# A change to a kernel

A Trainium2 kernel in Tile. Each change is traced through the code before it is run; then its result is given, and at the end why.

## The inputs

From the reference program:

~~~python
D_MODEL = 1024
BATCH = 1
SEQ = 2048
DEPTH = 1
DEC_BATCH = 8
DEC_SEQ = 8
PAST_LEN = 16384
PAGE_SIZE = 128
MIX_WIDTH = D_MODEL
SGU_WIDTH = MIX_WIDTH // 2
SGU_GROUPS = 8
SGU_GROUP_DIM = SGU_WIDTH // SGU_GROUPS
SGU_CHUNK = 128
RET_WIDTH = MIX_WIDTH - SGU_WIDTH
RET_HEADS = 4
RET_DK = RET_WIDTH // RET_HEADS
RET_DV = RET_WIDTH // RET_HEADS
RET_CHUNK = 128
ROPE_THETA = 10000.0
PLE_DIM = 256
RMS_EPS = 1e-6
LN_EPS = 1e-5
IN_WIDTH = 3 * SGU_WIDTH + RET_HEADS * (2 * RET_DK + 2 * RET_DV)
kernel_name = "hybrid_sgu_retention_decode_step"
_drawn_inputs = setup_inputs
def setup_inputs(seed: int = 0) -> dict:
    key = jax.random.key(seed)
    ks = jax.random.split(key, 16)
    f32 = jnp.float32
    nrm = lambda k, shape, s: jax.random.normal(k, shape, f32) * s
    return {
        "x_prompt": nrm(ks[0], (BATCH, SEQ, D_MODEL), 1.0),
        "x_sample": nrm(ks[1], (DEC_BATCH, DEC_SEQ, D_MODEL), 1.0),
        "state_ret": nrm(ks[2], (DEPTH, DEC_BATCH, RET_HEADS, RET_DK, RET_DV), 0.5),
        "p_prompt": nrm(ks[3], (DEPTH, BATCH, SEQ, PLE_DIM), 1.0),
        "p_sample": nrm(ks[4], (DEPTH, DEC_BATCH, DEC_SEQ, PLE_DIM), 1.0),
        "w_in": nrm(ks[5], (DEPTH, D_MODEL, IN_WIDTH), D_MODEL ** -0.5),
        "w_out": nrm(ks[6], (DEPTH, MIX_WIDTH, D_MODEL), MIX_WIDTH ** -0.5),
        "norm_pre": 1.0 + nrm(ks[7], (DEPTH, D_MODEL), 0.05),
        "norm_post": 1.0 + nrm(ks[8], (DEPTH, D_MODEL), 0.05),
        "sgu_w": nrm(ks[9], (DEPTH, SGU_GROUPS, SGU_CHUNK, SGU_CHUNK), SGU_CHUNK ** -0.5),
        "sgu_b": 1.0 + nrm(ks[10], (DEPTH, SGU_GROUPS, SGU_CHUNK), 0.1),
        "sgu_ln": 1.0 + nrm(ks[11], (DEPTH, SGU_WIDTH), 0.05),
        "ret_gn": 1.0 + nrm(ks[12], (DEPTH, RET_HEADS * RET_DV), 0.05),
        "w_ple_proj": nrm(ks[13], (DEPTH, PLE_DIM, D_MODEL), PLE_DIM ** -0.5),
        "w_ple_gate": nrm(ks[14], (DEPTH, D_MODEL, D_MODEL), D_MODEL ** -0.5),
    }
def setup_inputs(seed=0):
    import zlib
    import numpy as np
    out = dict(_drawn_inputs(seed))
    spreads = {}
    factors = {}
    for name, (base, spread) in spreads.items():
        noise = np.random.default_rng([zlib.crc32(name.encode()), seed]).standard_normal(out[name].shape)
        drawn = base * np.exp(spread * noise) if base else spread * noise
        out[name] = __import__('jax').numpy.asarray(drawn.astype(out[name].dtype))
    for name, factor in factors.items():
        out[name] = (out[name] * factor).astype(out[name].dtype)
    return out
~~~

## The kernel

This version passes the check below. Parts that the changes do not touch are left out, as marked.

~~~python
import heapq
import math
from contextlib import ExitStack
import numpy as np
import concourse.bacc as bacc
import concourse.bass as bass
import concourse.tile as tile
from concourse import bass_utils, mybir
from concourse._compat import with_exitstack
F32 = mybir.dt.float32
F32R = mybir.dt.float32r
BF16 = mybir.dt.bfloat16
AF = mybir.ActivationFunctionType
ALU = mybir.AluOpType
ENG = mybir.EngineType
P = 128
D = 1024
KD = 8
NT = 16
TS = 64
SB = 8
SL = 8
PAST = 16384
HEADS = 4
DK = 128
G = 8
RMS_EPS = 1e-6
LN_EPS = 1e-5
GELU_C = math.sqrt(2.0 / math.pi)
GELU_A = 0.044715
SAMPLE = NT
GAMMA = [1.0 - 2.0 ** (-5.0 - h) for h in range(HEADS)]
PH_T = 86
PH_S = 98
PH_U = 74
PH_O = 126
LAG_L = 14
LAG_O = 30
LAG_D = 12
LAG_W = 14
WARM = 36
WR = 5
class Stream:
    def __init__(self):
        self.count = 0
        self.live = []
        self.seq = 0
        self.events = []
    def at(self, count, fn):
        self.seq += 1
        heapq.heappush(self.events, (count, self.seq, fn))
    def later(self, lag, fn):
        self.at(self.count + lag, fn)
    def start(self, gen, lag=0):
        self.seq += 1
        item = [self.count + lag, self.seq, gen]
        self.live.append(item)
        return item
    def _step(self, item):
        try:
            lag = next(item[2])
            item[0] = self.count + (lag or 0)
        except StopIteration:
            self.live.remove(item)
    def _due(self):
        while self.events and self.events[0][0] <= self.count:
            heapq.heappop(self.events)[2]()
    def tick(self):
        self.count += 1
        self._due()
        for item in sorted((i for i in self.live if i[0] <= self.count), key=lambda i: (i[0], i[1])):
            self.pe = False
            self._step(item)
            if self.pe:
                break
    def finish(self, item):
        while item in self.live:
            self._step(item)
    def drain(self):
        while self.live or self.events:
            self.tick()
@with_exitstack
def hybrid_step(ctx: ExitStack, tc: tile.TileContext, a: dict):
    nc = tc.nc
    V, S, GP, PE, SY = nc.vector, nc.scalar, nc.gpsimd, nc.tensor, nc.sync
    const = ctx.enter_context(tc.tile_pool(name="const", bufs=1))
    ring = ctx.enter_context(tc.tile_pool(name="ring", bufs=48))
    big = ctx.enter_context(tc.tile_pool(name="big", bufs=10))
    work = ctx.enter_context(tc.tile_pool(name="work", bufs=2))
    ps_main = ctx.enter_context(tc.tile_pool(name="ps_main", bufs=4, space=bass.MemoryType.PSUM))
    ps_side = ctx.enter_context(tc.tile_pool(name="ps_side", bufs=4, space=bass.MemoryType.PSUM))
    dram = ctx.enter_context(tc.tile_pool(name="dram", bufs=1, space=bass.MemoryType.DRAM))
    uid = [0]
    def name(s):
        uid[0] += 1
        return f"{s}_{uid[0]}"
    def wtile(shape, dt=F32):
        return ring.tile(shape, dt, tag="W", name=name("W"))
    def vtile(shape, dt=F32):
        return work.tile(shape, dt, tag="v2", name=name("v2"), bufs=8)
    def xtile(shape, dt=F32):
        return big.tile(shape, dt, tag="X", name=name("X"))
    def t2k(shape, dt=F32):
        return work.tile(shape, dt, tag="t2", name=name("t2"), bufs=10)
    def t1k(shape, dt=F32):
        return work.tile(shape, dt, tag="t1", name=name("t1"), bufs=9)
    def c4k(shape, dt=F32):
        return work.tile(shape, dt, tag="c4", name=name("c4"), bufs=2)
    def tiny(w):
        return work.tile([P, w], F32, tag="tiny", name=name("ti"), bufs=16)
    def zbank():
        return ps_main.tile([P, 512], F32, tag="z", name=name("z"))
    def sbank():
        return ps_side.tile([P, 512], F32, tag="s", name=name("s"))
    f = lambda ap: ap.bitcast(F32)
    specs = dict(npre=[P, KD], mask=[P, HEADS, P], tril=[P, P], cols=[P, 16], sbias=[P, G], sbias_s=[TS, G], mask_s=[TS, TS], maskb=[TS, SB])
    cst = {k: const.tile(s, F32, name="c_" + k) for k, s in specs.items()}
    npre, mask, tril, cols, sbias, sbias_s, mask_s, maskb = (cst[k] for k in specs)
    SY.dma_start(out=npre, in_=a["npre"])
    wk = {False: cols[:, 0:4], True: cols[0:TS, 4:8]}
    epsd = {False: cols[:, 8:12], True: cols[0:TS, 12:16]}
    rsall = const.tile([P, NT + 1, 4], F32, name="rsall")
    nhalf = const.tile([P, 2], F32, name="nhalf")
    GP.memset(nhalf, -0.5)
    zero = const.tile([P, P], BF16, name="zero")
    GP.memset(zero, 0.0)
    warm = const.tile([P, 1], F32, name="warm")
    S.activation(out=warm, in_=nhalf[:, 0:1], func=AF.Tanh)
    mixT = [dram.tile([4 if t < NT else 2, P, KD, 32], F32, name=f"mixT{t}") for t in range(NT + 1)]
    x2T = [dram.tile([4 if t < NT else 2, P, KD, 32], F32, name=f"x2T{t}") for t in range(NT + 1)]
    x2d = [dram.tile([P if t < NT else TS, D], F32, name=f"x2d{t}") for t in range(NT + 1)]
    st = Stream()
    np_ = lambda t: TS if t == SAMPLE else P
    def store(dst, src, q=None):
        st.later(LAG_D, lambda: (q or SY).dma_start(out=dst, in_=src))
    def blocks(tile_, src, n):
        nk = src.shape[1] // P
        out = tile_.rearrange("p (b k r) -> p b k r", b=4, r=32)
        V.transpose(out=out.rearrange("p b k r -> p k b r"), in_=src.rearrange("p (k b r) -> p k b r", b=4, r=32))
        return out
    def scatter(dst, src, n, qu=None):
        def go(q):
            (qu or SY).dma_start(
                out=dst[q].rearrange("(b c) k r -> c b k r", b=4), in_=src[32 * q : 32 * q + 32]
            )
        for q in range(n // 32):
            st.later(LAG_D + 3 * q, lambda q=q: go(q))
    def mm(out, l, r, start, stop):
        st.pe = True
        PE.matmul(out, lhsT=l, rhs=r, start=start, stop=stop)
    def weight_pass(specs):
        table, steps = {}, []
        for spec in specs:
            cell = []
            def load(spec=spec, cell=cell):
                raw = work.tile([P, 512], F32, tag="wr", name=name("wr"), bufs=WR)
                SY.dma_start(out=raw, in_=spec[2])
                cell.append(raw)
            def high(spec=spec, cell=cell):
                raw, sc = cell[0], spec[3]
                hi = wtile([P, 512], F32R)
                if sc is None:
                    S.copy(out=hi, in_=raw)
                else:
                    S.activation(out=hi, in_=raw, func=AF.Copy, scale=sc)
                cell.append(hi)
            def low(spec=spec, cell=cell):
                (raw, hi), sc = cell, spec[3]
                lo = wtile([P, 512], F32R)
                if sc is None:
                    V.tensor_tensor(out=lo, in0=raw, in1=f(hi), op=ALU.subtract)
                else:
                    V.scalar_tensor_tensor(out=lo, in0=raw, scalar=sc, in1=f(hi), op0=ALU.mult, op1=ALU.subtract)
                table[spec[0], spec[1]] = (hi, lo)
                cell.clear()
            steps.append((load, high, low))
        return table, steps
    def fill(steps, counts):
        for (load, high, low), c in zip(steps, counts):
            st.at(c - LAG_W, load)
            st.at(c, high)
            st.at(c + 3, low)
    def in_specs(groups):
        return [(g, k, a["w_in"][g, k], npre[:, k : k + 1]) for g in groups for k in range(KD)]
    def split_cols(raw, t, eng):
        if t == SAMPLE:
            cat = xtile([P, KD, P], F32R)
            hi, lo, ops = cat[:, :, 0:TS], cat[:, :, TS:P], (cat,)
        else:
            hi, lo = ops = xtile([P, KD, P], F32R), xtile([P, KD, P], F32R)
        if len(raw.shape) == 4:
            hi, lo = (o.rearrange("p k (a r) -> p a k r", r=32) for o in (hi, lo))
        S.copy(out=hi, in_=raw)
        yield 5
        eng.tensor_tensor(out=lo, in0=raw, in1=f(hi), op=ALU.subtract)
        return ops
    def load_xT(t):
        raw = xtile([P, KD, TS if t == SAMPLE else P])
        SY.dma_start(out=raw, in_=(a["xsT"] if t == SAMPLE else a["xT"][t]))
        return raw
    def load_tok(t):
        raw = xtile([P, D])
        SY.dma_start(out=raw[0 : np_(t)], in_=(a["xs"] if t == SAMPLE else a["x"][t]))
        return raw
    def main_mms(t, ops, table, g, ks, bank):
        out = []
        n = len(ks)
        for i, k in enumerate(ks):
            first, last = i == 0, i == n - 1
            if t == SAMPLE:
                out.append(lambda k=k, first=first: mm(bank[0], ops[0][0][:, k, :], table[g, k][0], first, False))
                out.append(lambda k=k, last=last: mm(bank[0], ops[0][0][:, k, :], table[g, k][1], False, last))
            else:
                out.append(lambda k=k, first=first: mm(bank[0], ops[0][0][:, k, :], table[g, k][0], first, False))
                out.append(lambda k=k: mm(bank[0], ops[0][0][:, k, :], table[g, k][1], False, False))
                out.append(lambda k=k, last=last: mm(bank[0], ops[0][1][:, k, :], table[g, k][0], False, last))
        return out
    def result_of(t, bank):
        yield 1
        if t != SAMPLE:
            return bank
        c = t2k([TS, 512])
        S.copy(out=c, in_=bank[TS:P, :])
        yield 3
        V.tensor_tensor(out=c, in0=bank[0:TS, :], in1=c, op=ALU.add)
        yield 3
        return c
    def rms_scale(out, ssq, n, scale):
        GP.tensor_scalar(out=out, in0=ssq, scalar1=scale, scalar2=RMS_EPS, op0=ALU.mult, op1=ALU.add)
        GP.tensor_tensor(out=out, in0=out, in1=nhalf[0:n, 0:1], op=ALU.pow)
    sgu = {}
    def sgu_weights():
        raw = xtile([P, G, P])
        SY.dma_start(out=raw, in_=a["sguT"])
        yield 20
        V.tensor_tensor(out=raw, in0=raw, in1=tril.unsqueeze(1).broadcast_to([P, G, P]), op=ALU.mult)
        hi, lo = c4k([P, G, P], F32R), c4k([P, G, P], F32R)
        yield 6
        S.copy(out=hi, in_=raw)
        yield 5
        V.tensor_tensor(out=lo, in0=raw, in1=f(hi), op=ALU.subtract)
        sgu["w"] = (hi, lo)
    def sgu_norm():
        lnw = work.tile([P, 512], F32, tag="lc", name="lnw", bufs=1)
        SY.dma_start(out=lnw, in_=a["sgu_ln"])
        sgu["ln"] = lnw
    def sgu_weights_sample():
        raw = t2k([TS, G, TS])
        SY.dma_start(out=raw, in_=a["sguT_s"])
        yield 16
        V.tensor_tensor(out=raw, in0=raw, in1=mask_s.unsqueeze(1).broadcast_to([TS, G, TS]), op=ALU.mult)
        hi, lo = t2k([TS, G, TS], F32R), t2k([TS, G, TS], F32R)
        yield 3
        S.copy(out=hi, in_=raw)
        yield 3
        V.tensor_tensor(out=lo, in0=raw, in1=f(hi), op=ALU.subtract)
        sgu["ws"] = (hi, lo)
    def gelu(src, t):
        n = np_(t)
        rs = rsall[0:n, t, 0:1]
        g = t2k([P, 512])[0:n]
        S.activation(out=g, in_=src, func=AF.Square, scale=rs)
        yield 4
        V.tensor_scalar(out=g, in0=g, scalar1=GELU_A, scalar2=1.0, op0=ALU.mult, op1=ALU.add)
        V.scalar_tensor_tensor(out=g, in0=src, scalar=rs, in1=g, op0=ALU.mult, op1=ALU.mult)
        yield 5
        S.activation(out=g, in_=g, func=AF.Tanh, scale=GELU_C)
        yield 4
        V.scalar_tensor_tensor(out=g, in0=g, scalar=1.0, in1=src, op0=ALU.add, op1=ALU.mult)
        return g
    sbatch = {}
    su_ = {}
    def s_post(t, part, bank):
        n = np_(t)
        src = yield from result_of(t, bank)
        rsh, s2 = rsall[0:n, t, 1:2], rsall[0:n, t, 2:3]
        b = t // 4
        if part == 0:
            w = yield from gelu(src, t)
            stt = tiny(6)[0:n]
            V.bn_stats(out=stt, in_=w)
            mv = tiny(2)[0:n]
            V.bn_aggr(out=mv, in_=stt)
            yield 5
            fc = tiny(1)[0:n]
            GP.tensor_tensor(out=fc, in0=mv[:, 1:2], in1=rsall[0:n, t, 3:4], op=ALU.add)
            GP.tensor_tensor(out=fc, in0=fc, in1=nhalf[0:n, 0:1], op=ALU.pow)
            yield 6
            V.tensor_scalar(out=w, in0=w, scalar1=mv[:, 0:1], scalar2=fc, op0=ALU.subtract, op1=ALU.mult)
            yield 2
            GP.tensor_tensor(out=w, in0=w, in1=sgu["ln"][0:n], op=ALU.mult)
            yield 7
            if t == SAMPLE:
                store(a["o_sguv"], w)
                hi, lo = t2k([TS, 512], F32R), t2k([TS, 512], F32R)
                S.copy(out=hi, in_=w)
                yield 3
                V.tensor_tensor(out=lo, in0=w, in1=f(hi), op=ALU.subtract)
                sbatch["v", b] = (hi, lo)
            else:
                if t % 4 == 0:
                    sbatch["v", b] = tuple(
                        [[vtile([P, 2, 4, 64], F32R) for _ in range(4)] for _ in range(2)]
                    )
                his, los = sbatch["v", b]
                for q in range(4):
                    o = his[q][:, :, t % 4, :]
                    i = w.rearrange("p (g c) -> p g c", g=G)[:, 2 * q : 2 * q + 2, :]
                    S.copy(out=o, in_=i)
                    yield 1
                    GP.tensor_tensor(out=los[q][:, :, t % 4, :], in0=i, in1=f(o), op=ALU.subtract)
        elif part == 1:
            su_[t] = yield from gelu(src, t)
        else:
            th = t2k([P, 512])[0:n]
            S.activation(out=th, in_=src, func=AF.Tanh, scale=rsh)
            yield 4
            V.scalar_tensor_tensor(out=th, in0=th, scalar=1.0, in1=src, op0=ALU.add, op1=ALU.mult)
            if t == SAMPLE:
                uu = t2k([TS, 512])
            else:
                if t % 2 == 0:
                    sbatch["u", t // 2] = xtile([P, 2, 512])
                uu = sbatch["u", t // 2][:, t % 2, :]
            while t not in su_:
                yield 1
            V.scalar_tensor_tensor(out=uu, in0=su_.pop(t), scalar=s2, in1=th, op0=ALU.mult, op1=ALU.mult)
            if t == SAMPLE:
                st.start(sgu_sample(uu), 40)
            elif t % 4 == 3:
                st.start(sgu_batch(b), 40)
    def sgu_batch(b):
        whi, wlo = sgu["w"]
        vh, vl = sbatch.pop(("v", b))
        us = [sbatch.pop(("u", 2 * b + j)) for j in range(2)]
        for q in range(4):
            ps = sbank().rearrange("p (g t c) -> p g t c", g=2, t=4)
            for j in range(2):
                g = 2 * q + j
                mm(ps[:, j], whi[:, g, :], vh[q][:, j], True, False)
                yield 0
                mm(ps[:, j], whi[:, g, :], vl[q][:, j], False, False)
                yield 0
                mm(ps[:, j], wlo[:, g, :], vh[q][:, j], False, True)
                yield 0
            yield 1
            for j in range(2):
                g = 2 * q + j
                for h in range(2):
                    u = us[h][:, :, 64 * g : 64 * g + 64]
                    V.scalar_tensor_tensor(
                        out=u, in0=ps[:, j, 2 * h : 2 * h + 2, :], scalar=sbias[:, g : g + 1], in1=u,
                        op0=ALU.add, op1=ALU.mult,
                    )
        for h in range(2):
            yield 2
            for i in range(2):
                bt = blocks(t2k([P, 512]), us[h][:, i, :], P)
                scatter(mixT[4 * b + 2 * h + i][:, :, 0:4, :], bt, P)
                yield 2
    def sgu_sample(uu):
        whi, wlo = sgu["ws"]
        vh, vl = sbatch.pop(("v", SAMPLE // 4))
        ps = sbank()
        for g in range(G):
            c = slice(64 * g, 64 * g + 64)
            mm(ps[0:TS, c], whi[:, g, :], vh[:, c], True, False)
            mm(ps[0:TS, c], whi[:, g, :], vl[:, c], False, False)
            mm(ps[0:TS, c], wlo[:, g, :], vh[:, c], False, True)
            yield 0
        yield 1
        for g in range(G):
            c = slice(64 * g, 64 * g + 64)
            V.scalar_tensor_tensor(
                out=uu[:, c], in0=ps[0:TS, c], scalar=sbias_s[:, g : g + 1], in1=uu[:, c], op0=ALU.add, op1=ALU.mult
            )
        scatter(mixT[SAMPLE][:, :, 0:4, :], blocks(t2k([TS, 512]), uu, TS), TS)
    def rms_of_x(t, tok):
        n = np_(t)
        junk = xtile([P, D])[0:n]
        acc = tiny(1)[0:n]
        S.activation(out=junk, in_=tok[0:n], func=AF.Square, accum_out=acc)
        yield 6
        r = rsall[0:n, t, 0:1]
        GP.tensor_scalar(out=acc, in0=acc, scalar1=1.0 / D, scalar2=RMS_EPS, op0=ALU.mult, op1=ALU.add)
        GP.tensor_tensor(out=r, in0=acc, in1=nhalf[0:n, 0:1], op=ALU.pow)
        GP.tensor_scalar(out=rsall[0:n, t, 3:4], in0=acc, scalar1=4.0 * LN_EPS, scalar2=None, op0=ALU.mult)
        GP.tensor_scalar(out=rsall[0:n, t, 1:2], in0=r, scalar1=0.5, scalar2=None, op0=ALU.mult)
        GP.tensor_tensor(out=rsall[0:n, t, 2:3], in0=rsall[0:n, t, 1:2], in1=rsall[0:n, t, 1:2], op=ALU.mult)
    ret = {}
    def r_qk(t, pr, bank):
        base = st.count - 24
# ... lines 393 to 398 left out
        t1, t2 = t2k([P, 4, 2, 64])[0:n], t2k([P, 4, 2, 64])[0:n]
        cosb = cs[0:n, 0:64].unsqueeze(1).broadcast_to([n, 8, 64])
        sinb = cs[0:n, 64:128].unsqueeze(1).broadcast_to([n, 8, 64])
        V.scalar_tensor_tensor(out=t1.rearrange("p x y c -> p (x y) c"), in0=v8, scalar=rs, in1=cosb, op0=ALU.mult, op1=ALU.mult)
        V.scalar_tensor_tensor(out=t2.rearrange("p x y c -> p (x y) c"), in0=v8, scalar=rs, in1=sinb, op0=ALU.mult, op1=ALU.mult)
        yield 6
        qk = t2k([P, 4, 2, 64])[0:n]
        GP.tensor_tensor(out=qk[:, :, 0, :], in0=t1[:, :, 0, :], in1=t2[:, :, 1, :], op=ALU.subtract)
        GP.tensor_tensor(out=qk[:, :, 1, :], in0=t1[:, :, 1, :], in1=t2[:, :, 0, :], op=ALU.add)
        qk = qk.rearrange("p x y c -> p x (y c)")
        w = wk[smp][:, 2 * pr : 2 * pr + 2].unsqueeze(2).broadcast_to([n, 2, P])
        GP.tensor_tensor(out=qk[:, 2:4, :], in0=qk[:, 2:4, :], in1=w, op=ALU.mult)
# ... lines 411 to 413 left out
        qkT = dram.tile([n // 32, P, 4, 32], F32, tag=f"qkT{n}", name=name("qkT"), bufs=4)
        scatter(qkT, bt, n)
        yield max(0, base + PH_T - LAG_L - st.count)
        raw = t2k([P, n // 32, 4, 32])
        SY.dma_start(out=raw, in_=qkT.rearrange("a p k r -> p a k r"))
        yield LAG_L
        T = t2k([P, 4, n])
        S.copy(out=T.rearrange("p k (a r) -> p a k r", r=32), in_=raw)
        ret["T", t] = (T, st.count + 3)
    def r_vg(t, pr, bank):
        n = np_(t)
        base = st.count - 48
# ... lines 426 to 428 left out
        S.activation(out=v.rearrange("p h e -> p (h e)"), in_=src[:, 0:256], func=AF.Copy, scale=rs)
        g = t1k([P, 256])[0:n]
        S.activation(out=g, in_=src[:, 256:512], func=AF.Tanh, scale=rsh)
        yield 4
        V.scalar_tensor_tensor(out=g, in0=g, scalar=1.0, in1=src[:, 256:512], op0=ALU.add, op1=ALU.mult)
        yield 2
        GP.tensor_tensor(out=g, in0=g, in1=ret["gn"][0:n, 256 * pr : 256 * pr + 256], op=ALU.mult)
        yield max(0, base + PH_U - st.count)
        yield from (r_sample if t == SAMPLE else r_tile)(t, pr, v, g)
    def r_scores(t, msk):
        n = np_(t)
        while ("T", t) not in ret or st.count < ret["T", t][1]:
            yield 2
        T = ret["T", t][0]
        ps = sbank()[0:n, 0 : 2 * n].rearrange("p (h c) -> p h c", h=2)
        for h in range(2):
            mm(ps[:, h, :], T[:, 2 + h, :], T[:, h, :], True, True)
            yield 0
        yield 1
        s = t1k([P, 2, n])[0:n]
        V.tensor_tensor(out=s, in0=ps, in1=msk, op=ALU.mult)
        ret["S", t] = s
    def r_norm(t, pr, ps, g):
        n = np_(t)
        smp = t == SAMPLE
        yield 1
        stt = tiny(12).rearrange("p (h s) -> p h s", h=2)[0:n]
        mv = tiny(4).rearrange("p (h s) -> p h s", h=2)[0:n]
        for h in range(2):
            V.bn_stats(out=stt[:, h, :], in_=ps[:, h, :])
        for h in range(2):
            V.bn_aggr(out=mv[:, h, :], in_=stt[:, h, :])
        yield 3
        hs = slice(2 * pr, 2 * pr + 2)
        fc = tiny(2)[0:n]
        GP.tensor_tensor(out=fc, in0=mv[:, :, 1], in1=epsd[smp][:, hs], op=ALU.add)
        GP.tensor_tensor(out=fc, in0=fc, in1=nhalf[0:n], op=ALU.pow)
        GP.tensor_scalar(out=fc, in0=fc, scalar1=rsall[0:n, t, 1:2], scalar2=None, op0=ALU.mult)
        yield 6
        o = t1k([P, 2, P])[0:n]
        for h in range(2):
            V.tensor_scalar(
                out=o[:, h, :], in0=ps[:, h, :], scalar1=mv[:, h, 0:1], scalar2=fc[:, h : h + 1],
                op0=ALU.subtract, op1=ALU.mult,
            )
        yield 3
        GP.tensor_tensor(out=o, in0=o, in1=g.rearrange("p (h e) -> p h e", h=2), op=ALU.mult)
        yield 4
        bt = blocks(t1k([P, 256])[0:n], o.rearrange("p h e -> p (h e)"), n)
        scatter(mixT[t][:, :, 4 + 2 * pr : 6 + 2 * pr, :], bt, n)
    def r_tile(t, pr, v, g):
        base = st.count - PH_U
        qk = ret.pop(("k", t))
        pu = sbank()[:, 0:256].rearrange("p (h e) -> p h e", h=2)
# ... lines 483 to 490 left out
        else:
            for h in range(2):
                V.scalar_tensor_tensor(
                    out=new[:, h, :], in0=old[:, h, :], scalar=GAMMA[2 * pr + h] ** P, in1=pu[:, h, :],
                    op0=ALU.mult, op1=ALU.add,
                )
        if t == NT - 1:
# ... lines 498 to 501 left out
        else:
            ret["st"] = new
        yield max(0, base + PH_S - st.count)
        yield from r_scores(t, mask[:, 2 * pr : 2 * pr + 2, :])
        T = ret.pop(("T", t))[0]
        yield max(0, base + PH_O - st.count)
        s = ret.pop(("S", t))
        po = sbank()[:, 0:256].rearrange("p (h e) -> p h e", h=2)
        for h in range(2):
            if t > 0:
                mm(po[:, h, :], T[:, h, :], old[:, h, :], True, False)
                yield 0
            mm(po[:, h, :], s[:, h, :], v[:, h, :], t == 0, True)
            yield 0
        yield from r_norm(t, pr, po, g)
    def r_sample_state(pr):
        for h in range(2):
            sts = []
            for q in range(2):
                s = wtile([P, 4, P])
                SY.dma_start(out=s, in_=a["state"][2 * pr + h, q])
                yield 20
                S.mul(out=s, in_=s, mul=GAMMA[2 * pr + h] ** SL)
                sts.append(s)
            z = wtile([P, 512])
            GP.memset(z, 0.0)
            yield 4
            ret["sst", h] = (sts, z)
    def r_sample(t, pr, v, g):
        yield from r_scores(t, mask_s.unsqueeze(1).broadcast_to([TS, 2, TS]))
        T, qk = ret.pop(("T", t))[0], ret.pop(("k", t))
        for h in range(2):
            z = ret["sst", h][1]
            V.tensor_copy(
                out=z[:, 0:504].rearrange("p (b q) -> p b q", q=72)[:, :, 0:SL],
                in_=T[:, h, 0:56].rearrange("p (b r) -> p b r", r=SL),
            )
            V.tensor_copy(out=z[:, 504:512], in_=T[:, h, 56:64])
            yield 4
        yield LAG_O
        s = ret.pop(("S", t))
        po = sbank()[0:TS, 0:256].rearrange("p (h e) -> p h e", h=2)
        for h in range(2):
            mm(po[:, h, :], s[:, h, :], v[:, h, :], True, False)
            yield 0
            sts, z = ret["sst", h]
            for b in range(SB):
                mm(po[:, h, :], z[:, 64 * b : 64 * b + 64], sts[b // 4][:, b % 4, :], False, b == SB - 1)
                yield 0
        yield from r_norm(t, pr, po, g)
        def by_batch(h, q):
            z = wtile([P, 4, P])[0:TS]
            GP.tensor_tensor(
                out=z,
                in0=v[:, h, :].unsqueeze(1).broadcast_to([TS, 4, P]),
                in1=maskb[:, 4 * q : 4 * q + 4].unsqueeze(2).broadcast_to([TS, 4, P]),
                op=ALU.mult,
            )
            return z.rearrange("p b e -> p (b e)")
        todo = [(h, q) for h in range(2) for q in range(2)]
        vz = {}
        for i in todo:
            vz[i] = by_batch(*i)
            yield 8
        for h, q in todo:
            pu = sbank()
            mm(pu, qk[:, 2 + h, :], vz.pop((h, q)), True, True)
            yield 1
            sts = ret["sst", h][0][q]
            flat = sts.rearrange("p b e -> p (b e)")
            V.tensor_tensor(out=flat, in0=pu, in1=flat, op=ALU.add)
            store(a["o_sts"][2 * pr + h, q], sts)
            yield 10
    class Unit:
        def __init__(self, kind, tiles, tables, pr=None):
            self.kind, self.tiles, self.tab, self.pr = kind, tiles, tables, pr
            self.raw, self.ops = {}, {}
            self.first = False
        def load(self):
            for t in self.tiles:
                if self.kind in ("S", "R"):
                    self.raw[t] = load_xT(t)
                    if self.kind == "R":
                        if t == SAMPLE:
                            st.start(r_sample_state(self.pr))
                        cs = work.tile([P, P], F32, tag="cs", name=name("cs"), bufs=3)
                        SY.dma_start(out=cs[0 : np_(t)], in_=a["cs"][t, 0 : np_(t)])
                        ret["cs", t] = cs
                    else:
                        self.raw["tok", t] = load_tok(t)
                else:
                    src = mixT if self.kind == "C1" else x2T
                    raw = xtile([P, np_(t) // 32, KD, 32])
                    SY.dma_start(out=raw, in_=src[t].rearrange("a p k r -> p a k r"))
                    self.raw[t] = raw
                    if self.kind == "C2":
                        p = t1k([P, 2, P])[:, :, 0 : np_(t)]
                        SY.dma_start(out=p, in_=(a["psT"] if t == SAMPLE else a["pT"][t]))
                        self.raw["p", t] = p
        def prep(self):
            for t in self.tiles:
# ... lines 603 to 609 left out
                else:
                    if self.kind == "C2":
                        p = self.raw["p", t]
                        if t == SAMPLE:
                            pc = t1k([P, 2, P], F32R)
                            S.copy(out=pc[:, :, 0:TS], in_=p)
                            yield 2
                            V.tensor_tensor(out=pc[:, :, TS:P], in0=p, in1=f(pc[:, :, 0:TS]), op=ALU.subtract)
                            self.ops["p", t] = (pc,)
                        else:
                            ph, pl = t1k([P, 2, P], F32R), t1k([P, 2, P], F32R)
                            S.copy(out=ph, in_=p)
                            yield 2
                            V.tensor_tensor(out=pl, in0=p, in1=f(ph), op=ALU.subtract)
                            self.ops["p", t] = (ph, pl)
                    self.ops[t] = yield from split_cols(self.raw.pop(t), t, V)
        def begin(self):
            t = self.tiles[0]
            if self.kind == "C1":
                self.raw["tok", t] = load_tok(t)
            elif self.kind == "C2":
                x2 = xtile([P, D])[0 : np_(t)]
                SY.dma_start(out=x2, in_=x2d[t])
                self.raw["x2", t] = x2
        def main(self):
            kind, seq = self.kind, []
            def group(t, ops, g, ks, post):
                bank = [None]
                mms = main_mms(t, ops, self.tab, g, ks, bank)
                first = mms[0]
                def begin():
                    bank[0] = zbank()
                    first()
                out = [(c, None) for c in [begin] + mms[1:]]
                out[-1] = (out[-1][0], lambda: st.start(post(bank[0])))
                return out
            opsof = lambda key: _Lazy(self.ops, key)
            if kind == "S":
                for part in range(3):
                    per = [
                        group(t, opsof(t), part, range(KD), lambda b, t=t, part=part: s_post(t, part, b))
                        for t in self.tiles
                    ]
                    if len(per) == 1:
                        seq += per[0]
                    else:
                        for k in range(KD):
                            for p in per:
                                seq += p[3 * k : 3 * k + 3]
            elif kind == "R":
                t, pr = self.tiles[0], self.pr
                seq += group(t, opsof(t), 3 + 2 * pr, range(KD), lambda b: r_qk(t, pr, b))
                seq += group(t, opsof(t), 4 + 2 * pr, range(KD), lambda b: r_vg(t, pr, b))
            elif kind == "C1":
                t = self.tiles[0]
                n = np_(t)
                acc = {}
                def post(g, bank):
                    src = (yield from result_of(t, bank))[0:n]
                    if g == 0:
                        acc["a"] = tiny(2)[0:n]
                    acc[g] = src
                    junk = t2k([P, 512])[0:n]
                    S.activation(out=junk, in_=src, func=AF.Square, accum_out=acc["a"][:, g : g + 1])
                    if g == 1:
                        yield 5
                        r = tiny(1)[0:n]
                        GP.tensor_tensor(out=r, in0=acc["a"][:, 0:1], in1=acc["a"][:, 1:2], op=ALU.add)
                        rms_scale(r, r, n, 1.0 / D)
                        yield 6
                        x2 = self.raw["tok", t][0:n]
                        for j in range(2):
                            c = slice(512 * j, 512 * j + 512)
                            w = t2k([P, 512])[0:n]
                            V.scalar_tensor_tensor(
                                out=w, in0=acc[j], scalar=r, in1=ret["npost"][0:n, c], op0=ALU.mult, op1=ALU.mult
                            )
                            yield 3
                            GP.tensor_tensor(out=x2[:, c], in0=x2[:, c], in1=w, op=ALU.add)
                        store(x2d[t], x2, S)
                        yield 12
                        bt = blocks(c4k([P, D])[0:n], x2, n)
                        scatter(x2T[t], bt, n, S)
                for g in range(2):
                    seq += group(t, opsof(t), g, range(KD), lambda b, g=g: post(g, b))
            else:
                t = self.tiles[0]
                n = np_(t)
                th = {}
                def post_gate(g, bank):
                    src = (yield from result_of(t, bank))[0:n]
                    w = t2k([P, 512])[0:n]
                    S.activation(out=w, in_=src, func=AF.Tanh, scale=0.5)
                    th[g] = w
                def post_ple(g, bank):
                    src = (yield from result_of(t, bank))[0:n]
                    while g not in th:
                        yield 1
                    yield 1
                    x2 = self.raw["x2", t]
                    c = slice(512 * g, 512 * g + 512)
                    V.scalar_tensor_tensor(out=th[g], in0=th[g], scalar=1.0, in1=src, op0=ALU.add, op1=ALU.mult)
                    V.scalar_tensor_tensor(out=x2[:, c], in0=th[g], scalar=0.5, in1=x2[:, c], op0=ALU.mult, op1=ALU.add)
                    store((a["o_ys"] if t == SAMPLE else a["o_y"][t])[:, c], x2[:, c])
# ... lines 714 to 718 left out
        def __init__(self, d, k):
            self.d, self.k = d, k
        def __getitem__(self, i):
            return self.d[self.k] if i == 0 else None
    order = list(range(8)) + [SAMPLE] + list(range(8, NT))
    tabS, fillS = weight_pass(in_specs([1, 0, 2]))
    class Remap:
        def __getitem__(self, gk):
            return tabS[[1, 0, 2][gk[0]], gk[1]]
    tabR, stepsR = [], []
    for pr in range(2):
# ... lines 730 to 744 left out
    def length(u):
        if u.first:
            return 144
        full = u.tiles[0] != SAMPLE
        return {"S": 72 if full else 48, "R": 48 if full else 32, "C1": 48 if full else 32, "C2": 60 if full else 40}[u.kind]
# ... lines 750 to 753 left out
    with tc.manual_schedule(engines={ENG.PE, ENG.SP, ENG.Activation, ENG.DVE, ENG.Pool}):
        idle = sbank()
        for _ in range(WARM):
            PE.matmul(idle[:, 0:P], lhsT=zero, rhs=zero, start=True, stop=True)
        u0 = units[0]
        for t in u0.tiles:
            u0.raw[t] = xtile([P, KD, P])
            u0.ops[t] = (xtile([P, KD, P], F32R), xtile([P, KD, P], F32R))
        def x_load(t, q):
            s = slice(2 * q, 2 * q + 2)
            SY.dma_start(out=u0.raw[t][:, s, :], in_=a["xT"][t, :, s, :])
        def x_split(t, q):
            s = slice(2 * q, 2 * q + 2)
            hi, lo = u0.ops[t]
            S.copy(out=hi[:, s, :], in_=u0.raw[t][:, s, :])
            GP.tensor_tensor(out=lo[:, s, :], in0=u0.raw[t][:, s, :], in1=f(hi[:, s, :]), op=ALU.subtract)
        for q in range(4):
            for j in range(2):
                x_load(u0.tiles[j], q)
                fillS[2 * q + j][0]()
                x_split(u0.tiles[j], q)
                fillS[2 * q + j][1]()
                fillS[2 * q + j][2]()
        def first_rms(t):
            tok = load_tok(t)
            st.start(rms_of_x(t, tok), 10)
        for j in range(16):
            st.at(6 * j, fillS[8 + j][0])
            st.at(6 * j + 14, fillS[8 + j][1])
            st.at(6 * j + 17, fillS[8 + j][2])
        st.at(14, lambda: first_rms(0))
        st.at(26, lambda: first_rms(1))
        st.at(36, sgu_norm)
        for j, key in enumerate(list(specs)[1:]):
            st.at(44 + 4 * j, lambda key=key: SY.dma_start(out=cst[key], in_=a[key]))
        st.start(sgu_weights(), 96)
        first8 = lambda u2: [begin[u2] + 12 * j for j in range(8)]
        fill(stepsR[0], [begin[unitsS[-1]] + 8 + 4 * j for j in range(8)] + [begin[unitsS[-1]] + 40 + 5 * j for j in range(8)])
        for steps, us in ((stepsR[1], unitsR[0]), (stepsC1, unitsR[1])):
            fill(steps, first8(us[-3]) + [begin[us[-1]] + 6 + 6 * j for j in range(8)])
        fill(stepsC2, [begin[unitsC1[-7]] + 40 * j for j in range(8)] + [begin[unitsC1[-1]] + c for c in (8, 14, *range(20, 68, 6), 70, 76)])
        for i, u in enumerate(units):
            if i + 2 < len(units):
                if i == 0:
                    st.at(60, units[1].load)
                    st.at(110, units[2].load)
                else:
                    units[i + 2].load()
            nxt = None
            if i + 1 < len(units):
                nxt = st.start(units[i + 1].prep(), 90 if i == 0 else 0)
            if u is unitsR[0][0]:
                ret["gn"] = work.tile([P, 512], F32, tag="lc", name="gnw", bufs=1)
                SY.dma_start(out=ret["gn"], in_=a["ret_gn"])
            if u is unitsC1[0]:
                ret["npost"] = c4k([P, D])
# ... lines 810 to 820 left out
def host_layout(x_prompt, x_sample, state_ret, p_prompt, p_sample, w_in, w_out, norm_pre, norm_post,
                sgu_w, sgu_b, sgu_ln, ret_gn, w_ple_proj, w_ple_gate):
    c = np.ascontiguousarray
    A = lambda v: np.asarray(v)
    x = A(x_prompt)[0].reshape(NT, P, D)
    xs = A(x_sample).reshape(TS, D)
    arr = {}
# ... lines 828 to 833 left out
    for pr in range(2):
# ... lines 835 to 841 left out
    rep = lambda v: c(np.tile(A(v)[0][None], (P, 1)))
# ... lines 843 to 845 left out
    arr["sguT_s"] = c(np.tile(sw[:, :SL, :SL].transpose(2, 0, 1), (SB, 1, SB)))
    sb = A(sgu_b)[0]
    arr["sbias"] = c(sb.T)
    arr["sbias_s"] = c(np.tile(sb[:, :SL].T, (SB, 1)))
    s0 = A(state_ret)[0]
    arr["state"] = c(s0.reshape(2, 4, HEADS, DK, DK).transpose(2, 0, 3, 1, 4))
    arr["pT"] = c(A(p_prompt)[0, 0].reshape(NT, P, 2, P).transpose(0, 3, 2, 1))
    arr["psT"] = c(A(p_sample)[0].reshape(TS, 2, P).transpose(2, 1, 0))
    return arr
def constants():
    arr = {}
    ex = -np.arange(64, dtype=np.float32) / np.float32(64)
    inv = (10000.0 ** ex.astype(np.float64)).astype(np.float32)
    cs = np.zeros((NT + 1, P, P), np.float32)
    for t in range(NT + 1):
        pos = np.arange(P) + P * t if t < NT else PAST + np.arange(P) % SL
        ang = (pos.astype(np.float32)[:, None] * inv[None]).astype(np.float64)
        cs[t, :, 0:64], cs[t, :, 64:128] = np.cos(ang), np.sin(ang)
    arr["cs"] = cs
    j = np.arange(P)
    gam = np.array(GAMMA)
    tril = (j[:, None] <= j[None, :]).astype(np.float32)
    arr["tril"] = tril
    arr["mask"] = (tril[:, None, :] * gam[None, :, None] ** -P).astype(np.float32)
    s = np.arange(TS)
    same = s[:, None] // SL == s[None, :] // SL
    arr["mask_s"] = (same & (s[:, None] <= s[None, :])).astype(np.float32)
    arr["maskb"] = (s[:, None] // SL == np.arange(SB)[None]).astype(np.float32)
    cols = np.zeros((P, 16), np.float64)
    for o, (idx, cl, more) in enumerate(((j, P, P), (j % SL, SL, 0))):
        cols[:, 4 * o : 4 * o + 4] = gam[None] ** (more + cl - 1.0 - idx[:, None]) * DK ** -0.5
        cols[:, 8 + 4 * o : 12 + 4 * o] = LN_EPS / gam[None] ** (2.0 * (idx[:, None] - cl + 1.0))
    arr["cols"] = cols.astype(np.float32)
    return arr
OUTS = {
    "o_y": (NT, P, D),
    "o_ys": (TS, D),
    "o_stp": (DK, HEADS, DK),
    "o_sts": (HEADS, 2, DK, 4, DK),
    "o_sguv": (TS, 512),
}
def kernel(**inputs):
    arrays = host_layout(**inputs)
    arrays.update(constants())
    nc = bacc.Bacc("TRN2", target_bir_lowering=False, num_devices=1)
    aps = {}
    for k, v in arrays.items():
        aps[k] = nc.dram_tensor(k, v.shape, mybir.dt.from_np(v.dtype), kind="ExternalInput").ap()
    for k, shp in OUTS.items():
        aps[k] = nc.dram_tensor(k, shp, F32, kind="ExternalOutput").ap()
    with tile.TileContext(nc) as tc:
        hybrid_step(tc, aps)
    if not nc.is_finalized():
# ... lines 899 to 904 left out
    sts = np.asarray(out["o_sts"]).transpose(1, 3, 0, 2, 4).reshape(SB, HEADS, DK, DK)[None]
# ... lines 906 to 908 left out
~~~

## The check

Each version is built for the chip and then run in the instruction-level simulator with its race detector on. The run must end, and the outputs must be finite and agree with the reference within bounds. A version can fail by a data race, a semaphore race, a deadlock, NaN or inf, wrong values, a read of memory that it has not written, or a refusal by the build. The simulator fills memory that was never written with NaN and refuses most reads of bytes that still belong to an earlier tile. Tile gives a tile its slot at its first write; tiles of one tag take their slots in the order in which the code first writes them, while other ready work may be reordered; a deadlock over slots is found when the kernel is built.

## Change 1, to the kernel above

~~~diff
--- before.py
+++ after.py
@@ -30,16 +30,15 @@
 GELU_A = 0.044715
 SAMPLE = NT
 GAMMA = [1.0 - 2.0 ** (-5.0 - h) for h in range(HEADS)]
-PH_T = 86
-PH_S = 98
+PH_T = 98
+PH_S = 108
 PH_U = 74
-PH_O = 126
+PH_O = 132
 LAG_L = 14
 LAG_O = 30
 LAG_D = 12
 LAG_W = 14
 WARM = 36
-WR = 5
 class Stream:
     def __init__(self):
         self.count = 0
@@ -84,7 +83,7 @@
     nc = tc.nc
     V, S, GP, PE, SY = nc.vector, nc.scalar, nc.gpsimd, nc.tensor, nc.sync
     const = ctx.enter_context(tc.tile_pool(name="const", bufs=1))
-    ring = ctx.enter_context(tc.tile_pool(name="ring", bufs=48))
+    ring = ctx.enter_context(tc.tile_pool(name="ring", bufs=52))
     big = ctx.enter_context(tc.tile_pool(name="big", bufs=10))
     work = ctx.enter_context(tc.tile_pool(name="work", bufs=2))
     ps_main = ctx.enter_context(tc.tile_pool(name="ps_main", bufs=4, space=bass.MemoryType.PSUM))
@@ -103,7 +102,7 @@
     def t2k(shape, dt=F32):
         return work.tile(shape, dt, tag="t2", name=name("t2"), bufs=10)
     def t1k(shape, dt=F32):
-        return work.tile(shape, dt, tag="t1", name=name("t1"), bufs=9)
+        return work.tile(shape, dt, tag="t1", name=name("t1"), bufs=11)
     def c4k(shape, dt=F32):
         return work.tile(shape, dt, tag="c4", name=name("c4"), bufs=2)
     def tiny(w):
@@ -113,7 +112,7 @@
     def sbank():
         return ps_side.tile([P, 512], F32, tag="s", name=name("s"))
     f = lambda ap: ap.bitcast(F32)
-    specs = dict(npre=[P, KD], mask=[P, HEADS, P], tril=[P, P], cols=[P, 16], sbias=[P, G], sbias_s=[TS, G], mask_s=[TS, TS], maskb=[TS, SB])
+    specs = dict(npre=[P, KD], mask=[P, HEADS, P], tril=[P, P], cols=[P, 16], sbias=[P, G], sbias_s=[TS, G], mask_s=[TS, TS], maskb=[P, SB])
     cst = {k: const.tile(s, F32, name="c_" + k) for k, s in specs.items()}
     npre, mask, tril, cols, sbias, sbias_s, mask_s, maskb = (cst[k] for k in specs)
     SY.dma_start(out=npre, in_=a["npre"])
@@ -153,7 +152,7 @@
         for spec in specs:
             cell = []
             def load(spec=spec, cell=cell):
-                raw = work.tile([P, 512], F32, tag="wr", name=name("wr"), bufs=WR)
+                raw = wtile([P, 512])
                 SY.dma_start(out=raw, in_=spec[2])
                 cell.append(raw)
             def high(spec=spec, cell=cell):
@@ -249,12 +248,7 @@
         SY.dma_start(out=raw, in_=a["sguT_s"])
         yield 16
         V.tensor_tensor(out=raw, in0=raw, in1=mask_s.unsqueeze(1).broadcast_to([TS, G, TS]), op=ALU.mult)
-        hi, lo = t2k([TS, G, TS], F32R), t2k([TS, G, TS], F32R)
-        yield 3
-        S.copy(out=hi, in_=raw)
-        yield 3
-        V.tensor_tensor(out=lo, in0=raw, in1=f(hi), op=ALU.subtract)
-        sgu["ws"] = (hi, lo)
+        sgu["ws"] = raw
     def gelu(src, t):
         n = np_(t)
         rs = rsall[0:n, t, 0:1]
@@ -292,11 +286,7 @@
             yield 7
             if t == SAMPLE:
                 store(a["o_sguv"], w)
-                hi, lo = t2k([TS, 512], F32R), t2k([TS, 512], F32R)
-                S.copy(out=hi, in_=w)
-                yield 3
-                V.tensor_tensor(out=lo, in0=w, in1=f(hi), op=ALU.subtract)
-                sbatch["v", b] = (hi, lo)
+                sbatch["v", b] = w
             else:
                 if t % 4 == 0:
                     sbatch["v", b] = tuple(
@@ -359,14 +349,11 @@
                 scatter(mixT[4 * b + 2 * h + i][:, :, 0:4, :], bt, P)
                 yield 2
     def sgu_sample(uu):
-        whi, wlo = sgu["ws"]
-        vh, vl = sbatch.pop(("v", SAMPLE // 4))
+        v = sbatch.pop(("v", SAMPLE // 4))
         ps = sbank()
         for g in range(G):
             c = slice(64 * g, 64 * g + 64)
-            mm(ps[0:TS, c], whi[:, g, :], vh[:, c], True, False)
-            mm(ps[0:TS, c], whi[:, g, :], vl[:, c], False, False)
-            mm(ps[0:TS, c], wlo[:, g, :], vh[:, c], False, True)
+            mm(ps[0:TS, c], sgu["ws"][:, g, :], v[:, c], True, True)
             yield 0
         yield 1
         for g in range(G):
@@ -515,57 +502,99 @@
             yield 0
         yield from r_norm(t, pr, po, g)
     def r_sample_state(pr):
+        ret["maskq"] = wtile([P, SB, TS])
+        SY.dma_start(out=ret["maskq"], in_=a["maskq"])
         for h in range(2):
-            sts = []
+            sts, split = [], []
             for q in range(2):
                 s = wtile([P, 4, P])
                 SY.dma_start(out=s, in_=a["state"][2 * pr + h, q])
                 yield 20
                 S.mul(out=s, in_=s, mul=GAMMA[2 * pr + h] ** SL)
                 sts.append(s)
-            z = wtile([P, 512])
-            GP.memset(z, 0.0)
+                for j in range(2):
+                    c = wtile([P, 2, 2, P], F32R)
+                    i = s[:, 2 * j : 2 * j + 2, :]
+                    S.copy(out=c[:, :, 0, :], in_=i)
+                    yield 3
+                    V.tensor_tensor(out=c[:, :, 1, :], in0=i, in1=f(c[:, :, 0, :]), op=ALU.subtract)
+                    split.append(c)
             yield 4
-            ret["sst", h] = (sts, z)
+            ret["sst", h] = (sts, split)
+    def masked_queries(qs):
+        out = []
+        for q in range(2):
+            z = wtile([P, 4, 2, TS], F32R)
+            for i in range(2):
+                GP.tensor_tensor(
+                    out=z[:, :, i, :],
+                    in0=f(qs[:, i, :]).unsqueeze(1).broadcast_to([P, 4, TS]),
+                    in1=ret["maskq"][:, 4 * q : 4 * q + 4, :],
+                    op=ALU.mult,
+                )
+            out.append(z)
+            yield 4
+        return out
     def r_sample(t, pr, v, g):
         yield from r_scores(t, mask_s.unsqueeze(1).broadcast_to([TS, 2, TS]))
         T, qk = ret.pop(("T", t))[0], ret.pop(("k", t))
+        zs = []
         for h in range(2):
-            z = ret["sst", h][1]
-            V.tensor_copy(
-                out=z[:, 0:504].rearrange("p (b q) -> p b q", q=72)[:, :, 0:SL],
-                in_=T[:, h, 0:56].rearrange("p (b r) -> p b r", r=SL),
-            )
-            V.tensor_copy(out=z[:, 504:512], in_=T[:, h, 56:64])
-            yield 4
+            qs = wtile([P, 2, TS], F32R)
+            S.copy(out=qs[:, 0, :], in_=T[:, h, :])
+            yield 2
+            V.tensor_tensor(out=qs[:, 1, :], in0=T[:, h, :], in1=f(qs[:, 0, :]), op=ALU.subtract)
+            zs.append((yield from masked_queries(qs)))
         yield LAG_O
         s = ret.pop(("S", t))
-        po = sbank()[0:TS, 0:256].rearrange("p (h e) -> p h e", h=2)
+        po = sbank().rearrange("p (h s e) -> p h s e", h=2, s=2)
         for h in range(2):
-            mm(po[:, h, :], s[:, h, :], v[:, h, :], True, False)
-            yield 0
-            sts, z = ret["sst", h]
+            split = ret["sst", h][1]
             for b in range(SB):
-                mm(po[:, h, :], z[:, 64 * b : 64 * b + 64], sts[b // 4][:, b % 4, :], False, b == SB - 1)
+                z = zs[h][b // 4][:, b % 4].rearrange("p s r -> p (s r)")
+                mm(po[:, h], z, split[b // 2][:, b % 2], b == 0, b == SB - 1)
                 yield 0
-        yield from r_norm(t, pr, po, g)
-        def by_batch(h, q):
-            z = wtile([P, 4, P])[0:TS]
+                if b == 0:
+                    mm(po[0:TS, h, 0, :], s[:, h, :], v[:, h, :], False, False)
+                    yield 0
+        yield 1
+        o = t2k([TS, 2, 2, P])
+        S.copy(out=o, in_=po[TS:P])
+        yield 3
+        V.tensor_tensor(out=o, in0=po[0:TS], in1=o, op=ALU.add)
+        V.tensor_tensor(out=o[:, :, 0, :], in0=o[:, :, 0, :], in1=o[:, :, 1, :], op=ALU.add)
+        yield from r_norm(t, pr, o[:, :, 0, :], g)
+        kc, vc = wtile([P, 2, P], F32R), wtile([P, 4, P], F32R)
+        k = qk[:, 2:4, :]
+        S.copy(out=kc[0:TS], in_=k)
+        S.copy(out=vc[0:TS, 0:2, :], in_=v)
+        S.copy(out=vc[TS:P, 0:2, :], in_=v)
+        yield 6
+        V.tensor_tensor(out=kc[TS:P], in0=k, in1=f(kc[0:TS]), op=ALU.subtract)
+        V.tensor_tensor(out=vc[0:TS, 2:4, :], in0=v, in1=f(vc[0:TS, 0:2, :]), op=ALU.subtract)
+        yield 4
+        def by_batch(n, i, q):
+            z = wtile([P, 4, P], F32R)[0:n]
             GP.tensor_tensor(
                 out=z,
-                in0=v[:, h, :].unsqueeze(1).broadcast_to([TS, 4, P]),
-                in1=maskb[:, 4 * q : 4 * q + 4].unsqueeze(2).broadcast_to([TS, 4, P]),
+                in0=f(vc[0:n, i, :]).unsqueeze(1).broadcast_to([n, 4, P]),
+                in1=maskb[0:n, 4 * q : 4 * q + 4].unsqueeze(2).broadcast_to([n, 4, P]),
                 op=ALU.mult,
             )
             return z.rearrange("p b e -> p (b e)")
         todo = [(h, q) for h in range(2) for q in range(2)]
         vz = {}
-        for i in todo:
-            vz[i] = by_batch(*i)
-            yield 8
+        for h, q in todo:
+            vz[h, q] = []
+            for n, i in ((P, h), (TS, 2 + h)):
+                vz[h, q].append(by_batch(n, i, q))
+                yield 8
         for h, q in todo:
             pu = sbank()
-            mm(pu, qk[:, 2 + h, :], vz.pop((h, q)), True, True)
+            zh, zl = vz.pop((h, q))
+            mm(pu, kc[:, h, :], zh, True, False)
+            yield 0
+            mm(pu, kc[0:TS, h, :], zl, False, True)
             yield 1
             sts = ret["sst", h][0][q]
             flat = sts.rearrange("p b e -> p (b e)")
@@ -633,12 +662,12 @@
                 self.raw["x2", t] = x2
         def main(self):
             kind, seq = self.kind, []
-            def group(t, ops, g, ks, post):
+            def group(t, ops, g, ks, post, new_bank=zbank):
                 bank = [None]
                 mms = main_mms(t, ops, self.tab, g, ks, bank)
                 first = mms[0]
                 def begin():
-                    bank[0] = zbank()
+                    bank[0] = new_bank()
                     first()
                 out = [(c, None) for c in [begin] + mms[1:]]
                 out[-1] = (out[-1][0], lambda: st.start(post(bank[0])))
@@ -647,7 +676,8 @@
             if kind == "S":
                 for part in range(3):
                     per = [
-                        group(t, opsof(t), part, range(KD), lambda b, t=t, part=part: s_post(t, part, b))
+                        group(t, opsof(t), part, range(KD), lambda b, t=t, part=part: s_post(t, part, b),
+                              sbank if self.first and part == 1 else zbank)
                         for t in self.tiles
                     ]
                     if len(per) == 1:
@@ -778,9 +808,9 @@
             tok = load_tok(t)
             st.start(rms_of_x(t, tok), 10)
         for j in range(16):
-            st.at(6 * j, fillS[8 + j][0])
-            st.at(6 * j + 14, fillS[8 + j][1])
-            st.at(6 * j + 17, fillS[8 + j][2])
+            st.at(5 * j, fillS[8 + j][0])
+            st.at(5 * j + 14, fillS[8 + j][1])
+            st.at(5 * j + 17, fillS[8 + j][2])
         st.at(14, lambda: first_rms(0))
         st.at(26, lambda: first_rms(1))
         st.at(36, sgu_norm)
@@ -870,7 +900,8 @@
     s = np.arange(TS)
     same = s[:, None] // SL == s[None, :] // SL
     arr["mask_s"] = (same & (s[:, None] <= s[None, :])).astype(np.float32)
-    arr["maskb"] = (s[:, None] // SL == np.arange(SB)[None]).astype(np.float32)
+    arr["maskb"] = (j[:, None] % TS // SL == np.arange(SB)[None]).astype(np.float32)
+    arr["maskq"] = np.ascontiguousarray(np.broadcast_to(arr["maskb"].T[None, :, 0:TS], (P, SB, TS)))
     cols = np.zeros((P, 16), np.float64)
     for o, (idx, cl, more) in enumerate(((j, P, P), (j % SL, SL, 0))):
         cols[:, 4 * o : 4 * o + 4] = gam[None] ** (more + cl - 1.0 - idx[:, None]) * DK ** -0.5
~~~

### Trace

1. Hunks in order.
- PH_T 86→98, PH_S 98→108, PH_O 126→132; `WR` goes.
- Tag W gets 52 slots instead of 48, and t1 gets 11 instead of 9. Const `maskb` becomes [P, SB].
- Raw weight tiles move from tag wr to tag W.
- The SGU sample path drops its hi/lo splits and uses plain F32 operands.
- `r_sample_state` loads `maskq` and splits each state into `c` tiles. `masked_queries` builds z tiles.
- `r_sample` uses a full bank `po[P,2,2,P]`, sums its quarters, and builds kc, vc and eight masked value tiles.
- `group` takes `new_bank`; the first S unit's part 1 uses tag s.
- The first fills run at 5*j. The host makes `maskb` for 128 rows and adds `maskq`.

2. SBUF bytes per partition. Ring: +4 × 2 KiB. Tag wr: −5 × 2 KiB. t1: +2 × 1 KiB. The sum is 0. New W tiles: maskq 8·64, c 2·2·128, z 4·2·64 and vc 4·128 are each 512 fp32 = 2 KiB; qs and kc are smaller. No slot grows.

3. Do W slots run out in the first unit? tabS holds 24 specs, 48 tiles. Spec 23 (j=15) loads at 75, high at 89, low at 92. At 75 the highs through j=12 and lows through j=11 exist: 21 + 20 + 4 raws = 45. At 92: 24 + 23 + 1 raw, then the new low, 49. The limit is 52.

4. S to R handover. Loads come at `c - LAG_W`, that is begin−6, −2, +2, +6. Live: 49, 50, 51. Part 0 of the last S unit frees two tiles every three matmuls from +3 on, so +6 stands near 48 and the count falls from there. The second eight load from +26, after 16 tiles are free. R to R1 has 32 + 16 = 48, then raws at −8, −2 and +4, again about 50. C2 has 20 counts in its fill and the same shape. These slots wait only on readers written earlier.

5. W during the sample's R unit, with 32 weight tiles taken (two groups of eight k, hi and lo). State: maskq 1, s 4, c 8 = 13. Then per head one qs and two z: 2 + 4. Everything at once gives 32 + 13 + 6 = 51, and the first qs is already dead by then. After the `po` matmuls z and c die, and maskq is already dead; s 4, kc, vc and eight masked tiles make 46.

6. Does that tail meet the next fill? With the sample beginning at 0, r_sample starts its scores near 94, `po` near 148, the masked tiles near 196 to 260, and the final loop near 260 to 310. `first8(us[-3])` loads from 32 + 5·48 − 14 = 258. Then 46 plus a raw or two; each pass of the loop frees two masked tiles and one state in about 12 counts, while the fill adds two tiles per 12. It stays below 52.

7. Tag t1. Sample v and g now live to about 196 and 182, s to about 158. Tile 8 begins at 32, tile 9 at 80, tile 10 at 128. Near 157: sample 3, tile 8 v, g, s = 3, tile 9 v, g = 2, total 8. The tag of `new` is in the omitted part of r_tile. If it is t1, three more states make 11, exactly the limit. Around 181 to 192 the same count gives 10 or 11. So even the worse reading fits, though with no spare slot.

8. t2 and qkT: raw lives 84 to 98, T 98 to about 134, qk 30 to 74, period 48. A few overlap, far from 10. The sample path gives back the hi/lo tiles and adds one `o`. qkT is written near 53 to 62 and read at 84, with four buffers.

9. First uses. `table[g,k]` is looked up when the matmul lambda runs: part 1 spec j is low at 5j+17, used from 48+6j; j=7 gives 52 against 90. Part 2 ends at 92, and its matmuls begin at 96. `ret["sst",1]` is stored about 112 counts after a load two units (96 counts) ahead, so near 16; it is first needed after 148, once head 0's matmuls are written. `ret["maskq"]` is loaded before it.

10. `po` algebra. `split[b // 2][:, b % 2]` is [P,2,P]: splits are appended as 2q+j and hold batches 4q+2j and the next, so the index is right. z is [P,128]: columns 0–63 high query, 64–127 low. Output rows 0–63 hold qhi·Shi and qhi·Slo, rows 64–127 the qlo terms. `o` adds the lower half to the upper, then s=1 to s=0: the complete product.

11. Do accumulation bits break? b=0 starts with 128 rows and 256 columns, so all bits of head 0 are set. The score matmul into `po[0:TS, h, 0, :]` has start False and adds. Head 1's start clears the whole bank's bits but, by the Trainium skill's PSUM page, not the data, and head 0 has had its last matmul. The stop at b=7 covers all of `po[:, h]`. Closed.

12. Was every byte written? kc rows 0–63 come from ScalarE, 64–127 from `out=kc[TS:P]`. vc columns 0:2 are written on both halves, columns 2:4 on rows 0–63 only. `by_batch(TS, 2 + h, q)` reads rows 0–63 only. zh has 128 rows, matching kc: khi·vhi + klo·vhi; zl adds khi·vlo. `maskb` uses `j % TS // SL`, correct for both halves, and `j` is defined above it.

13. Operand rules. For kc[TS:P] both SBUF inputs start at partition 0, only the output at 64, so the skill's VectorE condition on two inputs in different quadrants is not met. GpSimd reads qs, vc and the masks, all SBUF. `o` takes one PSUM input. F32R operands are written by engines as F32R tiles. r_norm reads `o[:, :, 0, :]`, [64,2,128], as its indexing expects.

14. SGU sample: lhsT [64,64] and v [64,64] in F32, each a closed start/stop group on its own 64 columns; later starts leave earlier data. `w` is held by the name in sbatch until read, and the store only reads it. F32 costs no accuracy.

15. `sbank if self.first and part == 1`: two tag s banks beside `idle`, which has no reader. The first sgu_batch waits for tile 3. Four banks suffice.

16. Left-out lines (r_qk, r_vg, r_tile, main) cannot be checked. No fault was found. The riskiest access is the W allocation while the sample is in flight, closed by the 51 of 52 count in step 5; t1 is next. The forecast is a pass.

Verdict before the run: it passes the check (chance of passing: 82 in 100).

### Result

The version passed the check.

## Why change 1 passed

A near version deadlocked:

~~~text
DeadlockException: Deadlock detected!
Tile t1_723_4256 (needed by I-4257, InstTensorScalarPtr from kernel.py::456) is waiting for a slot of tag 't1' of pool 'work' (bufs=9); all of that tag's slots are held by t1_641_3866, t1_662_3959, t1_682_4062, t1_692_4106, t1_693_4108, t1_702_4183, t1_720_4248, t1_721_4251, t1_722_4253.
If the tiles on a line above must be live at the same time, raise bufs= for their tag or give some of them another tag.
  line 920, in kernel: with tile.TileContext(nc) as tc:
~~~

From that version to this one (the hunks that bear on the fault; 6 others are left out):

~~~diff
--- before.py
+++ after.py
@@ -103,5 +103,5 @@
         return work.tile(shape, dt, tag="t2", name=name("t2"), bufs=10)
     def t1k(shape, dt=F32):
-        return work.tile(shape, dt, tag="t1", name=name("t1"), bufs=9)
+        return work.tile(shape, dt, tag="t1", name=name("t1"), bufs=11)
     def c4k(shape, dt=F32):
         return work.tile(shape, dt, tag="c4", name=name("c4"), bufs=2)
@@ -535,5 +541,5 @@
         zs = []
         for h in range(2):
-            qs = t1k([P, 2, TS], F32R)
+            qs = wtile([P, 2, TS], F32R)
             S.copy(out=qs[:, 0, :], in_=T[:, h, :])
             yield 2
~~~

Tag t1 of pool `work` came nearest to breaking. In the retention steps `g` is a t1 tile, and `v`, whose allocation is in a left-out line, is probably one too; they wait for their `po` and `r_norm`. The later `PH_O = 132`, and the sample's long path, keep several tiles' pairs alive together. `r_norm` then needs one more for `o`, and another for `blocks(t1k([P, 256])...)`. `tag="t1", name=name("t1"), bufs=11` provides the room.

The near version had `bufs=9` and `qs = t1k([P, 2, TS], F32R)`. Its message shows nine tiles held while `t1_723_4256` waits, so ten were wanted at that write. The waiter is likely `o` of `r_norm`, whose first writer is `V.tensor_scalar` with pointer scalars. Which tile each holder is, the message does not say; whether `qs` was among them is not shown. The passing version adds two slots and moves `qs` to `wtile`. Each of these edits alone is not run.

The rule comes from the message: tiles live at once must not exceed `bufs` of their tag. The ring of 52 also suffices: 32 weights, 13 state tiles and 6 query tiles make 51. The near version's message names only t1.

On a chip. No chip run of this version is shown, and a pass in the simulator leaves that open.

The trace in hindsight. The forecast was right. Step 7 decided it: it counted sample, tile 8 and tile 9 tiles near count 157 as 3 + 3 + 2 = 8, added three possible states and compared 11 with `bufs=11`. The near message, ten wanted against nine slots, agrees that this tag was the tight one. Its "10" for 181 to 192 omits a tile list and is not confirmed by any run of this version. Step 7's states rest on the left-out part of `r_tile`. Step 16 ranked W as riskiest and t1 second; the near failure was in t1. The pass settles, at the build, the doubts over W slots and, in the simulator, those over the `po` accumulation and the `kc` and `vc` halves.

To carry over. When a change delays phases or lengthens one tile's path, recount the tiles of each shared tag that are live at the tightest moment, including the temporaries that must be written before older ones are released.
